# Interleaving of the second top-k selection with the dense expert loop, and staggering of the four gathered-expert blocks

A Trainium2 kernel in Tile, reviewed for correctness before it was run.

## The reference

~~~python
import math
import jax, jax.numpy as jnp
from jax import lax
import numpy as np
D_MODEL = 1024
BATCH = 1
SEQ = 1024
DEPTH = 1
CHUNK = 64
Q_BLOCK = 128
EPS = 1e-6
DIFF_HEADS = 8
DIFF_DH = 64
DIFF_W = DIFF_HEADS * 2 * DIFF_DH
CH_HEADS = 8
CH_DH = 64
CH_W = CH_HEADS * CH_DH
CH_LEFT = 8
REL_CLIP = 128
PEER_HEADS = 8
PEER_NKEYS = 128
PEER_NEXP = PEER_NKEYS * PEER_NKEYS
PEER_DKEY = 128
PEER_TOPK = 16
PEER_BLOCK = 128
IN_SIZES = (DIFF_W, DIFF_W, DIFF_W, CH_W, CH_W, CH_W, D_MODEL, D_MODEL)
IN_COLS = sum(IN_SIZES)
IN_SPLITS = tuple(int(s) for s in np.cumsum(IN_SIZES)[:-1])
kernel_name = "hybrid_diffattn_chunkattn_peer"
def rmsnorm(x, w):
    xf = x.astype(jnp.float32)
    y = xf * lax.rsqrt(jnp.mean(xf * xf, axis=-1, keepdims=True) + EPS)
    return (y * w.astype(jnp.float32)).astype(x.dtype)
def alibi_slopes(n_heads):
    return jnp.exp2(-8.0 * jnp.arange(1, n_heads + 1, dtype=jnp.float32) / n_heads)
def diff_attention(q, k, v, lq1, lk1, lq2, lk2, subln_w, lam_init):
    B, S = q.shape[0], q.shape[1]
    nqb = S // Q_BLOCK
    f32 = jnp.float32
    lam = (jnp.exp(jnp.sum(lq1.astype(f32) * lk1.astype(f32)))
           - jnp.exp(jnp.sum(lq2.astype(f32) * lk2.astype(f32))) + lam_init)
    k1, k2 = k[..., 0, :], k[..., 1, :]
    qb = jnp.moveaxis(q.reshape(B, nqb, Q_BLOCK, DIFF_HEADS, 2, DIFF_DH), 1, 0)
    slopes = alibi_slopes(DIFF_HEADS)
    kpos = jnp.arange(S, dtype=jnp.int32)
    scale = DIFF_DH ** -0.5
    def block(args):
        qblk, bi = args
        qpos = bi * Q_BLOCK + jnp.arange(Q_BLOCK, dtype=jnp.int32)
        dist = jnp.abs(qpos[:, None] - kpos[None, :]).astype(f32)
        bias = -slopes[:, None, None] * dist
        allowed = (kpos[None, :] // CHUNK) <= (qpos[:, None] // CHUNK)
        def probs(qq, kk):
            s = jnp.einsum('bqhd,bkhd->bhqk', qq, kk).astype(f32) * scale + bias
            return jax.nn.softmax(jnp.where(allowed, s, -jnp.inf), axis=-1)
        a = probs(qblk[..., 0, :], k1) - lam * probs(qblk[..., 1, :], k2)
        return jnp.einsum('bhqk,bkhe->bqhe', a.astype(v.dtype), v)
    o = lax.map(block, (qb, jnp.arange(nqb, dtype=jnp.int32)))
    o = jnp.moveaxis(o, 0, 1).reshape(B, S, DIFF_HEADS, 2 * DIFF_DH)
    o = rmsnorm(o, subln_w) * (1.0 - lam_init)
    return o.reshape(B, S, DIFF_W)
def chunk_attention(q, k, v, rel_table):
    B, S = q.shape[0], q.shape[1]
    nc = S // CHUNK
    band = (CH_LEFT + 1) * CHUNK
    f32 = jnp.float32
    qc = q.reshape(B, nc, CHUNK, CH_HEADS, CH_DH)
    pad = ((0, 0), (CH_LEFT * CHUNK, 0), (0, 0), (0, 0))
    kp = jnp.pad(k, pad).reshape(B, nc + CH_LEFT, CHUNK, CH_HEADS, CH_DH)
    vp = jnp.pad(v, pad).reshape(B, nc + CH_LEFT, CHUNK, CH_HEADS, CH_DH)
    kb = jnp.concatenate([kp[:, j:j + nc] for j in range(CH_LEFT + 1)], axis=2)
    vb = jnp.concatenate([vp[:, j:j + nc] for j in range(CH_LEFT + 1)], axis=2)
    r = jnp.arange(band, dtype=jnp.int32)
    qi = jnp.arange(CHUNK, dtype=jnp.int32)
    rel = qi[:, None] - r[None, :] + CH_LEFT * CHUNK
    bias = rel_table[:, jnp.clip(rel, -REL_CLIP, REL_CLIP) + REL_CLIP].astype(f32)
    valid = (jnp.arange(nc, dtype=jnp.int32)[:, None] * CHUNK - CH_LEFT * CHUNK + r[None, :]) >= 0
    s = jnp.einsum('bcqhd,bckhd->bhcqk', qc, kb).astype(f32) * (CH_DH ** -0.5) + bias[:, None]
    s = jnp.where(valid[:, None, :], s, -jnp.inf)
    p = jax.nn.softmax(s, axis=-1)
    o = jnp.einsum('bhcqk,bckhd->bcqhd', p.astype(v.dtype), vb)
    return o.reshape(B, S, CH_W)
def peer(xn, wq, keys, u, v):
    B, S, D = xn.shape
    xt = xn.reshape(-1, PEER_BLOCK, D)
    f32 = jnp.float32
    def block(xb):
        q = (xb @ wq).reshape(PEER_BLOCK, PEER_HEADS, 2, PEER_DKEY // 2)
        s1 = jnp.einsum('thd,hnd->thn', q[:, :, 0], keys[:, 0]).astype(f32)
        s2 = jnp.einsum('thd,hnd->thn', q[:, :, 1], keys[:, 1]).astype(f32)
        v1, i1 = lax.top_k(s1, PEER_TOPK)
        v2, i2 = lax.top_k(s2, PEER_TOPK)
        cand = (v1[..., :, None] + v2[..., None, :]).reshape(PEER_BLOCK, PEER_HEADS, PEER_TOPK * PEER_TOPK)
        sc, ci = lax.top_k(cand, PEER_TOPK)
        e = (jnp.take_along_axis(i1, ci // PEER_TOPK, axis=-1) * PEER_NKEYS
             + jnp.take_along_axis(i2, ci % PEER_TOPK, axis=-1))
        g = jax.nn.softmax(sc, axis=-1)
        ue = u[e]
        ve = v[e]
        hid = jnp.einsum('thkd,td->thk', ue, xb).astype(f32)
        a = (jax.nn.gelu(hid, approximate=False) * g).astype(xb.dtype)
        return jnp.einsum('thk,thkd->td', a, ve)
    return lax.map(block, xt).reshape(B, S, D)
def setup_inputs(seed: int = 0) -> dict:
    key = jax.random.key(seed)
    ks = jax.random.split(key, 20)
    n = jax.random.normal
    f32 = jnp.float32
    L, D = DEPTH, D_MODEL
    return {
        "x": n(ks[0], (BATCH, SEQ, D), f32),
        "norm1_w": 1.0 + 0.02 * n(ks[1], (L, D), f32),
        "w_in": n(ks[2], (L, D, IN_COLS), f32) * D ** -0.5,
        "b_gate": 0.01 * n(ks[3], (L, 2 * D), f32),
        "diff_lq1": 0.1 * n(ks[4], (L, DIFF_DH), f32),
        "diff_lk1": 0.1 * n(ks[5], (L, DIFF_DH), f32),
        "diff_lq2": 0.1 * n(ks[6], (L, DIFF_DH), f32),
        "diff_lk2": 0.1 * n(ks[7], (L, DIFF_DH), f32),
        "diff_subln_w": 1.0 + 0.02 * n(ks[8], (L, 2 * DIFF_DH), f32),
        "chunk_rel_bias": 0.1 * n(ks[9], (L, CH_HEADS, 2 * REL_CLIP + 1), f32),
        "w_branch_diff": n(ks[10], (L, DIFF_W, D), f32) * DIFF_W ** -0.5,
        "w_branch_chunk": n(ks[11], (L, CH_W, D), f32) * CH_W ** -0.5,
        "w_out": n(ks[12], (L, D, D), f32) * D ** -0.5,
        "norm2_w": 1.0 + 0.02 * n(ks[13], (L, D), f32),
        "peer_wq": n(ks[14], (L, D, PEER_HEADS * PEER_DKEY), f32) * D ** -0.5,
        "peer_keys": n(ks[15], (L, PEER_HEADS, 2, PEER_NKEYS, PEER_DKEY // 2), f32) * (PEER_DKEY // 2) ** -0.5,
        "peer_u": n(ks[16], (L, PEER_NEXP, D), f32) * D ** -0.5,
        "peer_v": n(ks[17], (L, PEER_NEXP, D), f32) * D ** -0.5,
        "final_norm_w": 1.0 + 0.02 * n(ks[18], (D,), f32),
    }
def reference(x, norm1_w, w_in, b_gate, diff_lq1, diff_lk1, diff_lq2, diff_lk2, diff_subln_w,
              chunk_rel_bias, w_branch_diff, w_branch_chunk, w_out, norm2_w, peer_wq, peer_keys,
              peer_u, peer_v, final_norm_w):
    B, S, D = x.shape
    h = x
    for l in range(DEPTH):
        lam_init = 0.8 - 0.6 * math.exp(-0.3 * l)
        xn = rmsnorm(h, norm1_w[l])
        proj = xn @ w_in[l]
        qd, kd, vd, qc, kc, vc, gd, gc = jnp.split(proj, IN_SPLITS, axis=-1)
        o_d = diff_attention(qd.reshape(B, S, DIFF_HEADS, 2, DIFF_DH),
                             kd.reshape(B, S, DIFF_HEADS, 2, DIFF_DH),
                             vd.reshape(B, S, DIFF_HEADS, 2 * DIFF_DH),
                             diff_lq1[l], diff_lk1[l], diff_lq2[l], diff_lk2[l], diff_subln_w[l], lam_init)
        o_c = chunk_attention(qc.reshape(B, S, CH_HEADS, CH_DH), kc.reshape(B, S, CH_HEADS, CH_DH),
                              vc.reshape(B, S, CH_HEADS, CH_DH), chunk_rel_bias[l])
        g_d = jax.nn.sigmoid(gd + b_gate[l, :D])
        g_c = jax.nn.sigmoid(gc + b_gate[l, D:])
        merged = g_d * (o_d @ w_branch_diff[l]) + g_c * (o_c @ w_branch_chunk[l])
        h = h + merged @ w_out[l]
        h = h + peer(rmsnorm(h, norm2_w[l]), peer_wq[l], peer_keys[l], peer_u[l], peer_v[l])
    return rmsnorm(h, final_norm_w)
_drawn_inputs = setup_inputs
def setup_inputs(seed=0):
    import zlib
    import numpy as np
    out = dict(_drawn_inputs(seed))
    spreads = {}
    factors = {'norm1_w': 3.607,
     'b_gate': 8.0,
     'diff_lk1': 4.352,
     'diff_lq2': 4.58,
     'diff_subln_w': 6.741,
     'chunk_rel_bias': 8.0,
     'norm2_w': 8.0,
     'peer_wq': 4.093,
     'peer_keys': 4.087,
     'peer_u': 4.519,
     'peer_v': 4.069,
     'final_norm_w': 2.907}
    for name, (base, spread) in spreads.items():
        noise = np.random.default_rng([zlib.crc32(name.encode()), seed]).standard_normal(out[name].shape)
        drawn = base * np.exp(spread * noise) if base else spread * noise
        out[name] = __import__('jax').numpy.asarray(drawn.astype(out[name].dtype))
    for name, factor in factors.items():
        out[name] = (out[name] * factor).astype(out[name].dtype)
    return out
~~~

## The kernel before

This version passed the check below.

Parts that the change does not touch are left out, as marked.

~~~python
from contextlib import ExitStack
import concourse.bass as bass
import concourse.tile as tile
from concourse import mybir
from concourse._compat import with_exitstack
F32 = mybir.dt.float32
F32R = mybir.dt.float32r
BF16 = mybir.dt.bfloat16
I32 = mybir.dt.int32
U32 = mybir.dt.uint32
AF = mybir.ActivationFunctionType
OP = mybir.AluOpType
P = 128
D = 1024
S = 1024
NB = S // P
KC = D // P
H = 8
EPS = 1e-6
BIG = 1.0e30
LAM_INIT = 0.2
TK = 16
NCH = 128
QD, KD, VD, QC, KCT, VC, GATE = 0, 8, 16, 24, 28, 32, 36
GROUPS = [[0, 1], [2, 3, 4, 5, 6, 7]]
DBLK = [2, 3, 4, 5]
SBLK = [0, 1, 6, 7]
ND = len(DBLK)
DT = ND * P
VBUFS = 4
RBUFS = 2
ABUFS = 4
TB = 32
JG = 4
PBUFS = 4
LAG = 1
GLAG = 2
GACT = 2
W1N = 46
HALVES = (slice(0, 64), slice(64, 128))
WBUFS = 3
GBUFS = 5
def weave(main, n, *sides):
    at = [0] * len(sides)
    i = 0
    for _ in main:
        i += 1
        for k, (g, m) in enumerate(sides):
            while at[k] < m * min(i, n) // n:
                next(g, None)
                at[k] += 1
    for g, _ in sides:
        for _ in g:
            pass
def chain(*gens):
    for g in gens:
        yield from g
@with_exitstack
def layer_kernel(ctx, tc, x, w1, w_in, b_gate, lq1, lk1, lq2, lk2, subln, rel,
                 w_bd, w_bc, w_out, w2, wq, keyst, u, v, ut, wf, identd, dmd, iotad, out):
    nc = tc.nc
    PSUM = bass.MemoryType.PSUM
    con = ctx.enter_context(tc.tile_pool(name="con", bufs=1))
    gp = ctx.enter_context(tc.tile_pool(name="gath", bufs=GBUFS))
    sms = ctx.enter_context(tc.tile_pool(name="sms", bufs=2))
    wp = ctx.enter_context(tc.tile_pool(name="wp", bufs=2))
    yza = ctx.enter_context(tc.tile_pool(name="yza", bufs=1))
    tkp = ctx.enter_context(tc.tile_pool(name="tkp", bufs=1))
    drp = ctx.enter_context(tc.tile_pool(name="dr", bufs=1, space=bass.MemoryType.DRAM))
    def load(pool, shape, src, name):
        t = pool.tile(shape, F32, name=name)
        nc.sync.dma_start(t, src)
        return t
    ident = load(con, [P, P], identd, "ident")
    iota = con.tile([P, P], F32, name="iota")
    sub = con.tile([P, 1], F32, name="sub")
    hbg = con.tile([P, 16], F32, name="hbg")
    w1c = load(con, [P, KC], w1, "w1c")
    iotaj = con.tile([P, TK, TK], BF16, name="iotaj")
    xn2d = [drp.tile([P, D], F32, name=f"xn2d{b}") for b in range(NB)]
    hd = [drp.tile([P, D], F32, name=f"hd{b}") for b in range(NB)]
    gdr = [drp.tile([P, NCH, TB], F32, name=f"gdr{i}") for i in range(DT // TB)]
    rst = {}
    ond = [drp.tile([P, 4 * P], F32, name=f"ond{h}") for h in range(H)]
    ocd = [drp.tile([P, 4 * P], F32, name=f"ocd{h}") for h in range(4)]
    cst = con.tile([P, 3], F32, name="cst")
    for i, c in enumerate((EPS, -0.5 * EPS, 1.5)):
        nc.vector.memset(cst[:, i:i + 1], c)
    def rsqrt(pool, ss, n, inv):
        m = ss.shape[0]
        kw = {} if n == 1 else {"bufs": 1}
        r0 = pool.tile([P, n], F32, name="nr0", tag=f"nr0{n}", **kw)[:m, :n]
        hm = pool.tile([P, n], F32, name="nhm", tag=f"nhm{n}", **kw)[:m, :n]
        q = pool.tile([P, n], F32, name="nq", tag=f"nq{n}", **kw)[:m, :n]
        r = pool.tile([P, n], F32, name="nr", tag=f"nr{n}", **kw)[:m, :n]
        nc.scalar.activation(hm, ss, AF.Identity, bias=cst[:m, 1:2], scale=-0.5 * inv)
        nc.scalar.activation(r0, ss, AF.Abs_reciprocal_sqrt, bias=cst[:m, 0:1], scale=inv)
        nc.scalar.activation(q, r0, AF.Square)
        if n == 1:
            nc.scalar.activation(q, q, AF.Identity, bias=cst[:m, 2:3], scale=hm)
            nc.scalar.activation(r, q, AF.Copy, scale=r0)
        else:
            nc.vector.tensor_mul(q, q, hm)
            nc.vector.scalar_tensor_tensor(r, q, 1.5, r0, op0=OP.add, op1=OP.mult)
        return r
    def split(raw, hi, lo):
        nc.scalar.copy(hi, raw)
        nc.vector.tensor_sub(lo, raw, hi.bitcast(F32))
    def mm3(o, w, xx, K):
        last = 3 * K - 1
# ... lines 111 to 116 left out
    fc = fstack.enter_context(tc.tile_pool(name="fcon", bufs=1))
    sm = fstack.enter_context(tc.tile_pool(name="sm", bufs=4))
    psp = fstack.enter_context(tc.tile_pool(name="ps", bufs=2, space=PSUM))
    dm = fc.tile([P, S], F32, name="dm")
    nlam = fc.tile([P, 1], F32, name="nlam")
    nbias = fc.tile([P, H, 256], F32, name="nbias")
    far = fc.tile([P, 384], F32, name="far")
    def setup():
# ... lines 125 to 132 left out
        for i, (a, b) in enumerate(((lq1, lk1), (lq2, lk2))):
            ta = sm.tile([P, 64], F32, name="lama", tag="lama", bufs=1)
            tb = sm.tile([P, 64], F32, name="lamb", tag="lamb", bufs=1)
            nc.sync.dma_start(ta, a.to_broadcast([P, 64]))
            nc.sync.dma_start(tb, b.to_broadcast([P, 64]))
            sacc = fc.tile([P, 1], F32, name=f"lams{i}")
            nc.vector.scalar_tensor_tensor(ta, ta, 1.0, tb, op0=OP.mult, op1=OP.mult, accum_out=sacc)
            e = fc.tile([P, 1], F32, name=f"lame{i}")
            nc.scalar.activation(e, sacc, AF.Exp)
            es.append(e)
        nc.vector.tensor_sub(nlam, es[1], es[0])
        nc.vector.tensor_scalar(nlam, nlam, -LAM_INIT, None, op0=OP.add)
        nc.vector.memset(far, 0.0)
        nc.vector.memset(far[64:128, 0:64], BIG)
        tfd = drp.tile([H, P, 384], F32, name="tfd")
        for h in range(0, H, 2):
            rb = gp.tile([P, D], F32, name="rb", tag="ge")[:, :768].rearrange("p (h f) -> p h f", h=2)
            nc.sync.dma_start(rb[:, :, 127:384], bass.AP(tensor=rel.tensor, offset=rel.offset + 257 * h,
                                                         ap=[[0, P], [257, 2], [1, 257]]))
            cb = sm.tile([P, 2], F32, name="cb", tag="cb")
# ... lines 153 to 158 left out
    def wtile(src, K=KC):
        raw = wp.tile([P, KC, P], F32, name="wr", tag="wr", bufs=WBUFS)[:, :K, :]
        nc.sync.dma_start(raw, src)
        hi = wp.tile([P, KC, P], F32R, name="wh", tag="wh")[:, :K, :]
        lo = wp.tile([P, KC, P], F32R, name="wl", tag="wl")[:, :K, :]
        split(raw, hi, lo)
        return hi, lo
    def transposes(srcs):
        o = psp.tile([P, 512], F32, name="tr", tag="tr")
# ... lines 168 to 173 left out
    def norm1(gi, xp):
        T = len(GROUPS[gi]) * P
        xh = xp.tile([P, KC, T], F32R, name="xh", tag="xh")
        xl = xp.tile([P, KC, T], F32R, name="xl", tag="xl")
        for i, b in enumerate(GROUPS[gi]):
            xt = wp.tile([P, KC, P], F32, name="xt", tag="wr", bufs=WBUFS).rearrange("p a b -> p (a b)")
            nc.sync.dma_start(xt, x[b * P:(b + 1) * P, :])
            xs = wp.tile([P, KC, P], F32, name="xs", tag="wl").rearrange("p a b -> p (a b)")
            ss = sm.tile([P, 1], F32, name="ss", tag="ss")
# ... lines 183 to 185 left out
            for g in range(2):
                o = transposes([xs[:, (4 * g + j) * P:(4 * g + j + 1) * P] for j in range(4)])
                for j in range(4):
# ... lines 189 to 192 left out
                    nc.vector.scalar_tensor_tensor(lo, oj, w1c[:, c:c + 1], hi.bitcast(F32), op0=OP.mult, op1=OP.subtract)
            yield
        dn[gi].x = (xh, xl)
    class Dense:
        def __init__(self, gi, stp):
            self.gi = gi
            self.stp = stp
            self.x = None
            T = self.T = len(GROUPS[gi]) * P
            for dst, n, nm in ((kd, 8, "kd"), (qd, 8, "qd"), (kc, 4, "kc"), (qc, 4, "qc"), (gd, 16, "gd")):
                dst[gi] = [drp.tile([P, T], F32, name=f"{nm}{gi}_{i}") for i in range(n)]
            vd[gi] = [drp.tile([T, P], F32, name=f"vd{gi}_{i}") for i in range(8)]
            vc[gi] = [drp.tile([T, P], F32, name=f"vc{gi}_{i}") for i in range(4)]
# ... lines 206 to 217 left out
        def upto(self, n):
            while self.done < min(n, len(self.steps)):
                self.steps[self.done]()
                self.done += 1
        def run(self):
            while self.done < len(self.steps):
                self.upto(self.done + 1)
                yield
        def proj(self, ct):
            w = wtile(w_in[ct])
            for c in range(0, self.T, 512):
                n = min(512, self.T - c)
                o = psp.tile([P, 512], F32, name="mm", tag="mm")[:, :n]
                mm3(o, w, [t[:, :, c:c + n] for t in self.x], KC)
                yield c, n // P, o
        def stage(self, n):
            return self.stp.tile([P, 512], F32, name="st", tag="st", bufs=3)[:, :n * P]
# ... lines 235 to 252 left out
    def attention(wk, LM, gi, blocks, tr, need, put_d, put_c):
        nb = len(blocks)
        T = nb * P
        t0 = (blocks[0] - GROUPS[gi][0]) * P
        def kv_load(ksrc, vsrc, qsrc, kb0):
            kt = wk.tile([P, LM], F32, name="kt", tag="kt")
            vt = wk.tile([P, LM // P, P], F32, name="vt", tag="vt")
            qt = wk.tile([P, T], F32, name="qt", tag="qt")
            for g2 in range(gi + 1):
                ob = GROUPS[g2][0]
                s0 = max(kb0, ob)
                e0 = min(blocks[-1] + 1, ob + len(GROUPS[g2]))
                if s0 >= e0:
                    continue
                nc.sync.dma_start(kt[:, (s0 - kb0) * P:(e0 - kb0) * P], ksrc[g2][:, (s0 - ob) * P:(e0 - ob) * P])
                nc.sync.dma_start(vt[:, s0 - kb0:e0 - kb0, :],
                                  vsrc[g2][(s0 - ob) * P:(e0 - ob) * P, :].rearrange("(n p) f -> p n f", p=P))
            nc.sync.dma_start(qt, qsrc[:, t0:t0 + T])
            return kt, vt, qt
        def sc_tile():
            return psp.tile([P, 512], F32, name="sc", tag="sc", bufs=3)
        def pv_tile():
            return psp.tile([P, 512], F32, name="pv", tag="pv", bufs=1)
        ssh = wk.tile([P, H * nb], F32, name="ssh", tag="ssh")
        ohs = {}
        scr = wk.tile([P, P], BF16, name="scr", tag="scr", bufs=1)
        kv = {}
        def softmax_in(todo):
            mns = [None] * len(todo)
            for n in range(len(todo[0][2])):
                os = []
# ... lines 284 to 288 left out
                for i, (q, k, pieces, pt, scale) in enumerate(todo):
                    k0, k1, bias = pieces[n]
                    d = k0 - pieces[0][0]
                    mn = sm.tile([P, 1], F32, name="mn", tag="mn", bufs=8)
                    nc.vector.tensor_tensor_reduce(pt[:, d:d + k1 - k0], os[i][:, :k1 - k0], bias, scale,
                                                   3.0e38 if mns[i] is None else mns[i], OP.add, OP.min, mn)
                    mns[i] = mn
            zs = []
            for i, (q, k, pieces, pt, scale) in enumerate(todo):
                d = pieces[-1][1] - pieces[0][0]
                z = sm.tile([P, 1], F32, name="z", tag="z", bufs=8)
# ... lines 300 to 302 left out
        def pv(pt, n, vt, v0):
            o = pv_tile()
            for c in range(0, n, 4):
                c1 = min(n, c + 4)
                t = transposes([pt[:, j * P:(j + 1) * P] for j in range(c, c1)])
                aT = wk.tile([P, min(4, LM // P), P], F32, name="aT", tag="aT", bufs=3)
# ... lines 309 to 312 left out
        def diff_a(h, i, qb):
# ... lines 314 to 320 left out
            pm = [wk.tile([P, LM], F32, name=f"p{m}", tag="p", bufs=PBUFS) for m in range(2)]
            Z = softmax_in([(qt[rs, i * P:(i + 1) * P], kt[rs], pieces, pt, 2.0 ** -(h + 1))
                            for rs, pt in zip(HALVES, pm)])
            rz1 = sm.tile([P, 1], F32, name="rz1", tag="rz1")
            rz2 = sm.tile([P, 1], F32, name="rz2", tag="rz2")
            f = sm.tile([P, 1], F32, name="f", tag="f")
# ... lines 327 to 330 left out
            if i % tr == 0:
                ohs[h] = wk.tile([P, tr, P], F32, name="oh", tag="oh")
# ... lines 333 to 342 left out
        def diff_end():
            r = rsqrt(sm, ssh, nb * H, 1.0 / P)
            t = psp.tile([P, 512], F32, name="tr", tag="tr")
            nc.tensor.transpose(t[:nb * H, :P], r, ident)
            rt = wk.tile([nb * H, P], F32, name="rt", tag="rt", bufs=1)
            nc.scalar.copy(rt, t[:nb * H, :P])
            rd = drp.tile([nb * H, P], F32, name=f"rst{blocks[0]}")
# ... lines 350 to 353 left out
        def chunk_a(hp, i, qb):
# ... lines 355 to 358 left out
            if i % tr == 0:
                och[hp] = wk.tile([P, tr, P], F32, name="och", tag="oh")
# ... lines 361 to 365 left out
            pts = [wk.tile([P, LM], F32, name=f"pc{m}", tag="p", bufs=PBUFS) for m in range(2)]
# ... lines 367 to 375 left out
            for z in softmax_in(todo):
                rz = sm.tile([P, 1], F32, name="rz", tag="rzc", bufs=8)
# ... lines 378 to 391 left out
        for h in range(H):
            for i, qb in enumerate(blocks):
                push(diff_a(h, i, qb))
                yield
        n = 0
        for hp in range(4):
            for i, qb in enumerate(blocks):
                push(chunk_a(hp, i, qb))
                n += 1
                if n == LAG + 1:
                    diff_end()
                yield
        while pend:
            pend.pop(0)()
    def merge(mp, gi, blocks, yz, on, ocx):
        nb = len(blocks)
        T = nb * P
        t0 = (blocks[0] - GROUPS[gi][0]) * P
        tg = blocks[0] * P
        def mm(src, xx, K=KC):
            w = wp.tile([P, KC, P], F32, name="wr", tag="wr", bufs=WBUFS)[:, :K, :]
            nc.sync.dma_start(w, src)
            o = psp.tile([P, 512], F32, name="mm", tag="mm")[:, :T]
# ... lines 415 to 417 left out
        rb = mp.tile([P, KC, T], F32, name="rb", tag="xr")
# ... lines 419 to 421 left out
        w2b = mp.tile([P, D], F32, name="w2b", tag="w2b")
        nc.sync.dma_start(w2b, w2.to_broadcast([P, D]))
        mT = mp.tile([P, KC, T], F32, name="mT", tag="mT")
        xr = mp.tile([P, nb, D], F32, name="xr", tag="xr")
        nc.sync.dma_start(xr, x[tg:tg + T, :].rearrange("(n p) f -> p n f", p=P))
        for c in range(KC):
            g12 = mp.tile([P, 2 * T], F32, name="g12", tag="gq", bufs=2)
# ... lines 429 to 435 left out
            nc.vector.tensor_add(mT[:, c, :], g1, g2)
            yield
        keyT = yz.tile([P, H, P], F32, name="keyT", tag="z")
        nc.sync.dma_start(keyT, keyst)
        for c in range(KC):
            o = mm(w_out[c], mT)
            s = mp.tile([P, T], F32, name="st", tag="st", bufs=2)
# ... lines 443 to 445 left out
            nc.vector.tensor_add(dst, dst, cols4(t, nb))
            yield
        x2 = yz.tile([P, KC, T], F32, name="x2", tag="y")
        for i, b in enumerate(blocks):
            xs = mp.tile([P, D], F32, name="xs", tag="mT")
            ss = sm.tile([P, 1], F32, name="ss", tag="ss")
            nc.sync.dma_start(hd[b], xr[:, i, :])
            nc.scalar.activation(xs, xr[:, i, :], AF.Square, accum_out=ss)
            r = rsqrt(sm, ss, 1, 1.0 / D)
            nc.vector.scalar_tensor_tensor(xs, xr[:, i, :], r, w2b, op0=OP.mult, op1=OP.mult)
            nc.sync.dma_start(xn2d[b], xs)
            for g in range(2):
                o = transposes([xs[:, (4 * g + j) * P:(4 * g + j + 1) * P] for j in range(4)])
                nc.scalar.copy(x2[:, 4 * g:4 * g + 4, i * P:(i + 1) * P], cols4(o, 4))
            yield
        for b in blocks:
            top1[b] = (tkp.tile([P, 2, H, TK], F32, name="vv", tag="vv", bufs=2),
                       tkp.tile([P, 2, H, TK], U32, name="iu", tag="iu", bufs=2))
        for h in range(H):
            o = mm(wq[h], x2)
            s = mp.tile([P, T], F32, name="st", tag="st", bufs=2)
            nc.scalar.copy(s, o)
            q = mp.tile([P, 2 * T], F32, name="qs", tag="gq", bufs=2)
            for m in range(2):
                o = psp.tile([P, 512], F32, name="sc", tag="sc", bufs=3)
# ... lines 471 to 474 left out
            for m in range(2):
                for i, b in enumerate(blocks):
                    k = m * nb + i
                    top16(q[:, k * P:(k + 1) * P], top1[b][0][:, m, h, :], top1[b][1][:, m, h, :])
            yield
    top1 = {}
    def top16(src, val, idx):
# ... lines 482 to 486 left out
    def choose(yz, b):
        def pt(shape, name, dt=F32):
            return tkp.tile(shape, dt, name=name, tag="tk" + name)
        vv, iu = top1[b]
        cand = yz.tile([P, H, 112], F32, name="cand", tag="z")
# ... lines 492 to 494 left out
        nc.vector.tensor_tensor(cand[:, :, 64:112].rearrange("p h (a b) -> p h a b", a=12),
                                vv[:, 0, :, 4:16].unsqueeze(3).to_broadcast([P, H, 12, 4]),
                                vv[:, 1, :, 0:4].unsqueeze(2).to_broadcast([P, H, 12, 4]), op=OP.add)
        yield
        sv = pt([P, H, TK], "sv")
        ci = pt([P, H, TK], "ci", U32)
        for h in range(H):
            top16(cand[:, h], sv[:, h, :], ci[:, h, :])
            if h % 2:
                yield
        pf = pt([P, H, TK], "pf")
        nc.scalar.copy(pf, ci)
        s4u = pt([P, H, TK], "s4u", U32)
        s2u = pt([P, H, TK], "s2u", U32)
        nc.vector.tensor_scalar(s4u, ci, 4, None, op0=OP.logical_shift_right)
        nc.vector.tensor_scalar(s2u, ci, 2, None, op0=OP.logical_shift_right)
        s4 = pt([P, H, TK], "s4")
        s2 = pt([P, H, TK], "s2")
# ... lines 513 to 520 left out
        nc.vector.tensor_sub(pos[:, 1], pf, s4)
        yield
        sel = con.tile([P, 2, H, TK], F32, name="sel", tag="sel", bufs=2)
        HH = H // 2
        for m in range(2):
            for hs in (slice(0, HH), slice(HH, H)):
                ohib = yz.tile([P, 2, HH, TK, TK], BF16, name="ohib", tag="y")
# ... lines 528 to 533 left out
                while n > 1:
                    nc.vector.tensor_add(oh[:, :, 0:n, :], oh[:, :, 0:n, :], oh[:, :, n:2 * n, :])
                    n //= 2
                nc.vector.tensor_add(sel[:, m, hs], oh[:, :, 0, :], oh[:, :, 1, :])
            yield
        g = con.tile([P, H, TK], F32, name="g", tag=f"g{b}" if b in SBLK else "g")
        nc.vector.tensor_sub(g, sv, sv[:, :, 0:1].to_broadcast([P, H, TK]))
# ... lines 541 to 545 left out
        if b in DBLK:
            it4 = con.tile([P, 4, P], F32, name="it4", tag="it4", bufs=2)
            t = transposes([sel[:, 0].rearrange("p a b -> p (a b)"), sel[:, 1].rearrange("p a b -> p (a b)"),
                            g.rearrange("p a b -> p (a b)")])
            nc.scalar.copy(it4[:, 0:3, :], cols4(t, 3))
            nc.scalar.activation(it4[:, 3, :], t[:, 2 * P:3 * P], AF.Copy, scale=-1.0)
            dsel[b] = it4
        if b in SBLK:
            ef = pt([P, H, TK], "row")
            nc.vector.scalar_tensor_tensor(ef, sel[:, 0], 128.0, sel[:, 1], op0=OP.mult, op1=OP.add)
            ei = con.tile([P, H * TK], I32, name="ei", tag=f"ei{b}")
            nc.vector.tensor_copy(ei, ef.rearrange("p a b -> p (a b)"))
            idx_of[b] = (ei, g)
        yield
    def gates(gk, segs):
        pend = []
        gst = None
        for k0 in segs:
            it4 = dsel[DBLK[k0]]
            for t in range(0, P, 4):
                if t % TB == 0:
                    gst = gk.tile([P, NCH, TB], F32, name="gst", tag="gst", bufs=2)
                o2 = gk.tile([P, 4, P], F32, name="o2", tag="o2", bufs=GLAG + 1)
                nc.vector.tensor_tensor(o2, iota.unsqueeze(1).to_broadcast([P, 4, P]),
                                        it4[:, 1, t:t + 4].unsqueeze(2).to_broadcast([P, 4, P]), op=OP.is_equal)
                o1 = gk.tile([P, 4, P], F32, name="o1", tag="o1", bufs=GLAG + 1)
                for k in range(4):
                    tk = slice(t + k, t + k + 1)
                    if k < GACT:
                        sq = gk.tile([P, P], F32, name="sq", tag="sq", bufs=2)
                        nc.scalar.activation(sq, iota, AF.Square, bias=it4[:, 0, tk], scale=-1.0)
                        nc.scalar.activation(o1[:, k, :], sq, AF.Relu, bias=it4[:, 2, tk], scale=it4[:, 3, tk])
                    else:
                        nc.vector.tensor_scalar(o1[:, k, :], iota, it4[:, 0, tk], it4[:, 2, tk],
                                                op0=OP.is_equal, op1=OP.mult)
                def later(n=k0 * P + t, t=t, o1=o1, o2=o2, gst=gst):
                    o = psp.tile([P, 512], F32, name="gg", tag="tr")
                    for k in range(4):
                        nc.tensor.matmul(o[:, k * P:(k + 1) * P], o2[:, k, :], o1[:, k, :], start=True, stop=True)
                    tt = t % TB
                    nc.scalar.copy(gst[:, :, tt:tt + 4].rearrange("p i t -> p t i"), cols4(o, 4))
                    if tt == TB - 4:
                        nc.sync.dma_start(gdr[n // TB], gst)
                pend.append(later)
                if len(pend) > GLAG:
                    pend.pop(0)()
                yield
        for f in pend:
            f()
    def dense_experts():
        T = DT
        with ExitStack() as st:
            dk = st.enter_context(tc.tile_pool(name="dk", bufs=2))
            smd = st.enter_context(tc.tile_pool(name="smd", bufs=2))
            xh = dk.tile([P, KC, T], F32R, name="x2h", bufs=1)
            xl = dk.tile([P, KC, T], F32R, name="x2l", bufs=1)
            with tc.tile_pool(name="dps0", bufs=2, space=PSUM) as pt:
                for i, b in enumerate(DBLK):
                    xs = wp.tile([P, KC, P], F32, name="xd", tag="wr", bufs=WBUFS).rearrange("p a b -> p (a b)")
                    nc.sync.dma_start(xs, xn2d[b])
                    for g in range(2):
                        o = pt.tile([P, 512], F32, name="trd", tag="trd")
                        for j in range(4):
                            nc.tensor.transpose(o[:, j * P:(j + 1) * P], xs[:, (4 * g + j) * P:(4 * g + j + 1) * P], ident)
                        dst = (slice(None), slice(4 * g, 4 * g + 4), slice(i * P, (i + 1) * P))
                        split(cols4(o, 4), xh[dst], xl[dst])
            pd = st.enter_context(tc.tile_pool(name="dps", bufs=1, space=PSUM))
            acc = [[pd.tile([P, 512], F32, name=f"acc{i}{hf}") for hf in range(2)] for i in range(3)]
            rest = dk.tile([P, D], F32, name="rest", bufs=1)
            nc.sync.dma_start(rest, hd[DBLK[3]])
            def second(j, a, b):
                for x, y in ((0, 0), (0, 1), (1, 0)):
                    kw = dict(start=(j == 0 and x == y), stop=(j == NCH - 1 and x == 1))
                    for i in range(3):
                        for hf in range(2):
                            nc.tensor.matmul(acc[i][hf], a[x][:, i * P:(i + 1) * P], b[y][:, hf * 512:hf * 512 + 512], **kw)
            def fourth(hf, chunks):
                o = pd.tile([P, 512], F32, name="acc3", tag="acc3")
                cs = slice(hf * 512, hf * 512 + 512)
                todo = [(a[x], b[y]) for _, a, b in chunks for x, y in ((0, 0), (0, 1), (1, 0))]
                for n, (aa, bb) in enumerate(todo):
                    nc.tensor.matmul(o, aa[:, 3 * P:4 * P], bb[:, cs], start=(n == 0), stop=(n == len(todo) - 1))
                nc.vector.tensor_add(rest[:, cs], rest[:, cs], o)
            def sums(chunks):
                two = len(chunks) == 2
                if two:
                    fourth(0, chunks)
                second(*chunks[-1])
                if two:
                    fourth(1, chunks)
                    chunks.clear()
            chunks = []
            new = None
            for j in range(NCH):
                uw = wtile(ut[j])
                vr = dk.tile([P, D], F32, name="vr", tag="vr", bufs=RBUFS)
                nc.sync.dma_start(vr, v[j * P:(j + 1) * P, :])
                vh = dk.tile([P, D], F32R, name="vh", tag="vh", bufs=VBUFS)
                vl = dk.tile([P, D], F32R, name="vl", tag="vl", bufs=VBUFS)
                for hf in range(2):
                    cs = slice(hf * 512, hf * 512 + 512)
                    split(vr[:, cs], vh[:, cs], vl[:, cs])
                if j % JG == 0:
                    gj = dk.tile([P, T // TB, JG, TB], F32, name="gj", tag="gj")
                    for i in range(T // TB):
                        nc.sync.dma_start(gj[:, i], gdr[i][:, j:j + JG, :])
                ph = pd.tile([P, 512], F32, name="ph", tag="ph")
                mm3(ph, uw, (xh, xl), KC)
                ge = dk.tile([P, T], F32, name="ge", tag="ge")
                nc.scalar.activation(ge, ph, AF.Gelu)
                nc.vector.tensor_mul(ge.rearrange("p (n t) -> p n t", t=TB), ge.rearrange("p (n t) -> p n t", t=TB),
                                     gj[:, :, j % JG, :])
                ah = dk.tile([P, T], F32R, name="ah", tag="ah", bufs=ABUFS)
                al = dk.tile([P, T], F32R, name="al", tag="al", bufs=ABUFS)
                split(ge, ah, al)
                if new:
                    chunks.append(new)
                    sums(chunks)
                new = (j, (ah, al), (vh, vl))
            def last(tag, src):
                t = wp.tile([P, KC, P], F32, name="last", tag=tag).rearrange("p a b -> p (a b)")
                nc.sync.dma_start(t, src)
                return t
            hxs = [last("wh", hd[b]) for b in DBLK[:2]]
            wfb = last("wl", wf.to_broadcast([P, D]))
            chunks.append(new)
            sums(chunks)
            for i, b in enumerate(DBLK):
                hx = rest
                if i < 3:
                    if i < 2:
                        hx = hxs[i]
                    else:
                        hx = dk.tile([P, D], F32, name="hx", tag="vr", bufs=RBUFS)
                        nc.sync.dma_start(hx, hd[b])
                    for hf in range(2):
                        dst = hx[:, hf * 512:(hf + 1) * 512]
                        nc.vector.tensor_add(dst, dst, acc[i][hf])
                sq = wp.tile([P, KC, P], F32, name="sq", tag="wr", bufs=WBUFS).rearrange("p a b -> p (a b)")
                final(hx, sq, smd, b * P, wfb)
    def final(acc, sq, pool, t0, wfb):
        n = acc.shape[0]
        ss = pool.tile([P, 1], F32, name="ssf", tag="ssf")[:n]
        nc.scalar.activation(sq, acc, AF.Square, accum_out=ss)
        r = rsqrt(pool, ss, 1, 1.0 / D)
        nc.vector.scalar_tensor_tensor(acc, acc, r, wfb[:n], op0=OP.mult, op1=OP.mult)
        nc.sync.dma_start(out[t0:t0 + n, :], acc)
    def experts(b):
        ei, g = idx_of[b]
        K = P
        xs = gp.tile([P, D], F32, name="xs2", tag="xs2", bufs=1)
        nc.sync.dma_start(xs, xn2d[b])
        acc = gp.tile([P, D], F32, name="acc", tag="acc", bufs=1)
        nc.sync.dma_start(acc, hd[b])
        g = g.rearrange("p a b -> p (a b)")
        hid = gp.tile([P, P], F32, name="hid", tag="hid", bufs=1)[:, :K]
        junk = gp.tile([P, D], BF16, name="junk", tag="junk", bufs=1)
        def gather(src, k):
            t = gp.tile([P, D], F32, name="ge", tag="ge")
            nc.gpsimd.indirect_dma_start(out=t, out_offset=None, in_=src,
                                         in_offset=bass.IndirectOffsetOnAxis(ap=ei[:, k:k + 1], axis=0))
            return t
        for k in range(K):
            t = gather(u, k)
            nc.vector.scalar_tensor_tensor(junk, t, 1.0, xs, op0=OP.mult, op1=OP.mult, accum_out=hid[:, k:k + 1])
        a = gp.tile([P, P], F32, name="a", tag="a", bufs=1)[:, :K]
        nc.scalar.activation(a, hid, AF.Gelu)
        nc.vector.tensor_mul(a, a, g)
        for k in range(K):
            t = gather(v, k)
            nc.vector.scalar_tensor_tensor(acc, t, a[:, k:k + 1], acc, op0=OP.mult, op1=OP.add)
        wfb = gp.tile([P, D], F32, name="wfb", tag="ge")
        nc.sync.dma_start(wfb, wf.to_broadcast([P, D]))
        final(acc, junk, sms, b * P, wfb)
    dn = [None, None]
    ons = {}
    def outputs(yz, T):
        return (yz.tile([P, KC, T], F32, name="on", tag="y"), yz.tile([P, 4, T], F32, name="ocx", tag="z"))
    def att_one(wk, b, yz):
        on, ocx = ons[b] = outputs(yz, P)
        yield from attention(wk, 2 * P, 0, [b], 1, lambda h: dn[0].upto(3 * h + 3),
                             lambda h, i, t: nc.scalar.activation(on[:, h, :], t, AF.Copy, scale=sub),
                             lambda h, i, t: nc.scalar.copy(ocx[:, h, :], t))
    def att_pair(wk, k, yz):
        on, ocx = ons[k] = outputs(yz, 2 * P)
        yield from attention(wk, (2 * k + 2) * P, 1, [2 * k, 2 * k + 1], 2, lambda h: dn[1].upto(3 * h + 3),
                             lambda h, i, t: nc.scalar.activation(on[:, h, :], t, AF.Copy, scale=sub),
                             lambda h, i, t: nc.scalar.copy(ocx[:, h, :], t))
    def att_rest(wk):
        def put(dst, i, t, scale):
            s = wk.tile([P, 2 * P], F32, name="oT", tag="oT")
            nc.scalar.activation(s, t, AF.Copy, scale=scale)
            nc.sync.dma_start(dst[:, i * P:(i + 2) * P], s)
        yield from attention(wk, S, 1, [4, 5, 6, 7], 2, lambda h: None,
                             lambda h, i, t: put(ond[h], i, t, sub),
                             lambda h, i, t: put(ocd[h], i, t, 1.0))
    def mop(k, mp, yz):
        on, ocx = outputs(yz, 2 * P)
        cs = slice((k - 2) * 2 * P, (k - 1) * 2 * P)
        for dst, src in ((on, ond), (ocx, ocd)):
            for h in range(len(src)):
                nc.sync.dma_start(dst[:, h, :], src[h][:, cs])
        yield from merge(mp, 1, [2 * k, 2 * k + 1], yz, on, ocx)
    def sel(blocks, yz):
        for b in sorted(blocks, key=lambda b: b not in DBLK):
            yield from choose(yz, b)
    def run(g):
        for _ in g:
            pass
    def pool(name):
        return tc.tile_pool(name=name, bufs=1)
    def wpool(name):
        return tc.tile_pool(name=name, bufs=2)
    with pool("x1") as x1, pool("stp") as stp:
        dn[1] = Dense(1, stp)
        dn[0] = Dense(0, stp)
        with pool("yz1") as yz1, wpool("at0") as wk:
            with pool("x0") as x0:
                run(norm1(0, x0))
                dn[0].upto(3)
                setup()
                dn[0].upto(6)
                weave(att_one(wk, 0, yza), 13, (dn[0].run(), 46))
            with pool("mp0") as mp:
                weave(merge(mp, 0, [0], yza, *ons[0]), 25, (att_one(wk, 1, yz1), 13))
                run(sel([0], yza))
                weave(merge(mp, 0, [1], yz1, *ons[1]), 25, (norm1(1, x1), 6))
            run(sel([1], yz1))
        with wpool("at1") as wk:
            dn[1].upto(6)
            weave(att_pair(wk, 1, yza), 25, (dn[1].run(), 46))
    with pool("yzb") as yzb, pool("mp") as mp:
        d1 = [k for k in range(ND) if DBLK[k] < 4]
        d2 = [k for k in range(ND) if DBLK[k] >= 4]
        with wpool("at2") as wk:
            weave(att_rest(wk), 49, (chain(merge(mp, 1, [2, 3], yza, *ons[1]), sel([2, 3], yza)), W1N))
        with pool("gk") as gk:
            weave(mop(2, mp, yzb), 26, (gates(gk, d1), 32 * len(d1)))
            weave(mop(3, mp, yza), 26, (chain(sel([4, 5], yzb), gates(gk, d2)), 18 + 32 * len(d2)))
    fstack.close()
    run(sel([6, 7], yza))
    dense_experts()
    for b in SBLK:
        experts(b)
def kernel(**inputs):
    import numpy as _np
    import concourse.bacc as _bacc
    import concourse.tile as _tile
    from concourse import mybir as _mybir
    from concourse.bass_utils import run_bass_kernel_spmd as _run
    i = {k: _np.asarray(a) for k, a in inputs.items()}
    def tiles(w):
        k, n = w.shape
        return w.reshape(k // 128, 128, n // 128, 128).transpose(2, 1, 0, 3)
    tok = _np.arange(128)[:, None]
    pos = _np.arange(1024)[None, :] - 896
    dmask = _np.abs(tok - pos).astype(_np.float32)
    dmask[0:64, 960:1024] = 1.0e30
    arrs = [
        ("x", i["x"][0]),
        ("w1", i["norm1_w"][0].reshape(8, 128).T),
        ("w_in", tiles(i["w_in"][0])),
        ("b_gate", i["b_gate"][0].reshape(16, 128).T),
        ("lq1", i["diff_lq1"]), ("lk1", i["diff_lk1"]), ("lq2", i["diff_lq2"]), ("lk2", i["diff_lk2"]),
        ("subln", i["diff_subln_w"].reshape(128, 1)),
        ("rel", i["chunk_rel_bias"][0][:, ::-1]),
        ("w_bd", tiles(i["w_branch_diff"][0])), ("w_bc", tiles(i["w_branch_chunk"][0])),
        ("w_out", tiles(i["w_out"][0])),
        ("w2", i["norm2_w"]),
        ("wq", tiles(i["peer_wq"][0])),
        ("keyst", i["peer_keys"][0].transpose(1, 3, 0, 2).reshape(128, 8, 128)),
        ("u", i["peer_u"][0]), ("v", i["peer_v"][0]),
        ("ut", i["peer_u"][0].reshape(128, 128, 8, 128).transpose(0, 3, 2, 1)),
        ("wf", i["final_norm_w"].reshape(1, 1024)),
        ("ident", _np.eye(128, dtype=_np.float32)),
        ("dm", dmask),
        ("iota", _np.tile(_np.arange(128, dtype=_np.float32), (128, 1))),
    ]
    nc = _bacc.Bacc("TRN2", target_bir_lowering=False, num_devices=1)
    arrays, args = {}, []
    for name, a in arrs:
        a = _np.ascontiguousarray(a)
        arrays[f"in_{name}_dram"] = a
        args.append(nc.dram_tensor(f"in_{name}_dram", a.shape, _mybir.dt.from_np(a.dtype), kind="ExternalInput").ap())
    args.append(nc.dram_tensor("out_0_dram", (1024, 1024), _mybir.dt.float32, kind="ExternalOutput").ap())
# ... lines 831 to 835 left out
~~~

## The change

The change hides the selection for blocks 6 and 7 inside the dense expert loop by advancing it three steps per trip, where it had run alone before the loop. It turns `experts` into a generator with two yield points, so that the u-gathers of block 6 are issued in the middle of the v-gathers of block 1 and the gather queue stays fed across the block boundary. The `acc` load moves behind the first yield so that its single buffer is not claimed early. The `wp` pool is opened after `yza` and `tkp`, and the split of `vr` becomes one full-width call.

~~~diff
--- before.py
+++ after.py
@@ -62,11 +62,11 @@
     PSUM = bass.MemoryType.PSUM
     con = ctx.enter_context(tc.tile_pool(name="con", bufs=1))
     gp = ctx.enter_context(tc.tile_pool(name="gath", bufs=GBUFS))
     sms = ctx.enter_context(tc.tile_pool(name="sms", bufs=2))
-    wp = ctx.enter_context(tc.tile_pool(name="wp", bufs=2))
     yza = ctx.enter_context(tc.tile_pool(name="yza", bufs=1))
     tkp = ctx.enter_context(tc.tile_pool(name="tkp", bufs=1))
+    wp = ctx.enter_context(tc.tile_pool(name="wp", bufs=2))
     drp = ctx.enter_context(tc.tile_pool(name="dr", bufs=1, space=bass.MemoryType.DRAM))
     def load(pool, shape, src, name):
         t = pool.tile(shape, F32, name=name)
         nc.sync.dma_start(t, src)
@@ -591,9 +591,9 @@
                     pend.pop(0)()
                 yield
         for f in pend:
             f()
-    def dense_experts():
+    def dense_experts(side, per):
         T = DT
         with ExitStack() as st:
             dk = st.enter_context(tc.tile_pool(name="dk", bufs=2))
             smd = st.enter_context(tc.tile_pool(name="smd", bufs=2))
@@ -641,11 +641,9 @@
                 vr = dk.tile([P, D], F32, name="vr", tag="vr", bufs=RBUFS)
                 nc.sync.dma_start(vr, v[j * P:(j + 1) * P, :])
                 vh = dk.tile([P, D], F32R, name="vh", tag="vh", bufs=VBUFS)
                 vl = dk.tile([P, D], F32R, name="vl", tag="vl", bufs=VBUFS)
-                for hf in range(2):
-                    cs = slice(hf * 512, hf * 512 + 512)
-                    split(vr[:, cs], vh[:, cs], vl[:, cs])
+                split(vr, vh, vl)
                 if j % JG == 0:
                     gj = dk.tile([P, T // TB, JG, TB], F32, name="gj", tag="gj")
                     for i in range(T // TB):
                         nc.sync.dma_start(gj[:, i], gdr[i][:, j:j + JG, :])
@@ -661,8 +659,10 @@
                 if new:
                     chunks.append(new)
                     sums(chunks)
                 new = (j, (ah, al), (vh, vl))
+                for _ in range(per):
+                    next(side, None)
             def last(tag, src):
                 t = wp.tile([P, KC, P], F32, name="last", tag=tag).rearrange("p a b -> p (a b)")
                 nc.sync.dma_start(t, src)
                 return t
@@ -694,10 +694,8 @@
         ei, g = idx_of[b]
         K = P
         xs = gp.tile([P, D], F32, name="xs2", tag="xs2", bufs=1)
         nc.sync.dma_start(xs, xn2d[b])
-        acc = gp.tile([P, D], F32, name="acc", tag="acc", bufs=1)
-        nc.sync.dma_start(acc, hd[b])
         g = g.rearrange("p a b -> p (a b)")
         hid = gp.tile([P, P], F32, name="hid", tag="hid", bufs=1)[:, :K]
         junk = gp.tile([P, D], BF16, name="junk", tag="junk", bufs=1)
         def gather(src, k):
@@ -707,12 +705,17 @@
             return t
         for k in range(K):
             t = gather(u, k)
             nc.vector.scalar_tensor_tensor(junk, t, 1.0, xs, op0=OP.mult, op1=OP.mult, accum_out=hid[:, k:k + 1])
+        yield
+        acc = gp.tile([P, D], F32, name="acc", tag="acc", bufs=1)
+        nc.sync.dma_start(acc, hd[b])
         a = gp.tile([P, P], F32, name="a", tag="a", bufs=1)[:, :K]
         nc.scalar.activation(a, hid, AF.Gelu)
         nc.vector.tensor_mul(a, a, g)
         for k in range(K):
+            if k == K // 2:
+                yield
             t = gather(v, k)
             nc.vector.scalar_tensor_tensor(acc, t, a[:, k:k + 1], acc, op0=OP.mult, op1=OP.add)
         wfb = gp.tile([P, D], F32, name="wfb", tag="ge")
         nc.sync.dma_start(wfb, wf.to_broadcast([P, D]))
@@ -782,12 +785,16 @@
         with pool("gk") as gk:
             weave(mop(2, mp, yzb), 26, (gates(gk, d1), 32 * len(d1)))
             weave(mop(3, mp, yza), 26, (chain(sel([4, 5], yzb), gates(gk, d2)), 18 + 32 * len(d2)))
     fstack.close()
-    run(sel([6, 7], yza))
-    dense_experts()
-    for b in SBLK:
-        experts(b)
+    dense_experts(sel([6, 7], yza), 3)
+    e0, e1, e6, e7 = (experts(b) for b in SBLK)
+    run(e0)
+    next(e1)
+    next(e1)
+    next(e6)
+    for e in (e1, e6, e7):
+        run(e)
 def kernel(**inputs):
     import numpy as _np
     import concourse.bacc as _bacc
     import concourse.tile as _tile
~~~

## The check

The check is the build for the chip, then a run in the instruction-level simulator with its race detector on. The run must end, and the outputs must be finite and agree with the reference within bounds. The ways it can end:

A. it passes
B. a data race: two accesses to the same memory (SBUF, PSUM or DRAM) that nothing orders, a PSUM bank conflict among them
C. a semaphore race: a wait that different increments can meet, or an increment or clear that is not ordered with a wait and can change what the wait sees
D. deadlock or hang: instructions wait on each other for ever, whether the build finds the cycle, the simulator stops, or the run times out
E. NaN or inf turns up in an output or on the way
F. wrong values: finite, but they differ from the reference by more than the check allows
G. a read of memory that was never written or still holds another tile's data, or an access out of bounds
H. the build refuses the kernel: no space, an operand or instruction that the hardware rules do not allow, or a check of the builder such as low-precision accumulation
I. the chip stops the program with an error

## The review, before the run

**Dense loop with the side generator.** `sel([6, 7], yza)` touches `tkp`, `yza` and `con`, all open for the whole kernel. The only `transposes` in the visible part of `choose` sits under `if b in DBLK`, and 6 and 7 are not there, so the closed `psp` is not used. The old code also ran this selection after `fstack.close()`. The old call `sel([4, 5], yzb)` was counted at 18 steps, so three per trip finishes in about six of 128 trips. `idx_of[6]` and `idx_of[7]` are therefore set before `experts` reads them. `dk` tiles share no tag with these pools. Safe.

**`split(vr, vh, vl)`.** Same bytes, same arithmetic, one pair of instructions instead of two. Safe.

**Pool order.** `wp` moves behind two pools that live equally long, so the total space is unchanged. Safe.

**Generators.** `e0, e1, e6, e7` bind `b` as an argument, and the bodies run lazily. Each block's two yields are consumed by `next` or `run`, so every block finishes and stores its output.

**Slots of `gp` in the staggered tail.** The emitted order is: all of e0; e1's u-phase; e1's v-gathers 0..63; e6's u-phase with 128 gathers; e1's v-gathers 64..127, `wfb` and `final`; then the rest of e6; then e7. Single-buffered tags across that overlap:
- `xs2`: e1's last read is in its u-phase, before e6 loads its own. Safe.
- `hid`: e1's last read is `nc.scalar.activation(a, hid, AF.Gelu)`, emitted before e6 starts. Safe.
- `acc` and `a`: e6 first writes them after its first yield, when e1 is finished. Safe.
- `junk`: not safe. It is allocated before the first yield with `bufs=1`, and it is used again at the very end by `final(acc, junk, sms, b * P, wfb)`, where `nc.scalar.activation(sq, acc, AF.Square, accum_out=ss)` writes it. e1's `junk` therefore stays live until e1's `final`. That call is emitted after e6's whole u-phase.

**Working out `junk`.**
1. e6's first `scalar_tensor_tensor(junk, t, 1.0, xs, ...)` is the first write of e6's `junk`. It needs the one slot, so it waits for e1's `final`.
2. e1's `final` reads `acc` after v-gathers 64..127, and `wfb` is also a `ge` tile. These 65 `ge` tiles come behind e6's 128 `ge` tiles in code order.
3. `ge` has `GBUFS = 5` slots. e6's gathers 0..4 need only `ei` and a free slot, so they take all five once e1's first half drains.
4. Each of those five is released only after the `scalar_tensor_tensor` that reads it, which is the instruction blocked in step 1. e6's gather 5 never gets a slot, so e1's gather 64 behind it never does either.

The cycle is e6 `junk` → e1 `final` → e1's `ge` tiles → e6's `ge` tiles → e6 `junk`. Other ready work may be reordered, but first writes within the `ge` tag keep code order, and e1's remaining vector work has no data. In the old code each block ended before the next began, so `junk` was always released in time.

**Races, NaN, values.** Tile derives the semaphores from the accesses, and no PSUM use changes. The `acc` load still follows the store of `hd[b]`. The arithmetic is the same apart from order across independent blocks.

The least trusted place is `junk` held by e1 across `next(e6)`. The slot cycle should be reported when the kernel is built, as a scheduling deadlock and not as a lack of space.

A 7%, B 1%, C 1%, D 86%, E 0.5%, F 1%, G 1.5%, H 1.5%, I 0.5%

Forecast: D

## The result

The version deadlocked.

~~~text
DeadlockException: Deadlock detected!
Tile acc_30346 (needed by I-30347, InstDMACopy from kernel.py::711) is waiting for a slot of tag 'acc' (without tag= or offset=, a tile's tag is its name) of pool 'gath' (bufs=1); all of that tag's slots are held by acc_29042.
Tile xs2_31006 (needed by I-31007, InstDMACopy from kernel.py::697) is waiting for a slot of tag 'xs2' (without tag= or offset=, a tile's tag is its name) of pool 'gath' (bufs=1); all of that tag's slots are held by xs2_29367.
Tile ge_29396 (needed by I-29399, InstDMACopy from kernel.py::703) is waiting for a slot of tag 'ge' (without tag= or offset=, a tile's tag is its name) of pool 'gath' (bufs=5); all of that tag's slots are held by ge_29371, ge_29376, ge_29381, ge_29386, ge_29391.
Tile junk_29370 (needed by I-29375, InstTensorScalarPtr from kernel.py::708) is waiting for a slot of tag 'junk' (without tag= or offset=, a tile's tag is its name) of pool 'gath' (bufs=1); all of that tag's slots are held by junk_28401.
If the tiles on a line above must be live at the same time, raise bufs= for their tag or give some of them another tag.
  line 838, in kernel: with _tile.TileContext(nc, schedule_with_timeline_sim=True) as tc:
~~~

## The repair

A later version passed the same check. Against the failing version:

~~~diff
--- before.py
+++ after.py
@@ -713,18 +713,19 @@
         nc.scalar.activation(a, hid, AF.Gelu)
         nc.vector.tensor_mul(a, a, g)
         for k in range(K):
             if k == K // 2:
                 yield
             t = gather(v, k)
             nc.vector.scalar_tensor_tensor(acc, t, a[:, k:k + 1], acc, op0=OP.mult, op1=OP.add)
         wfb = gp.tile([P, D], F32, name="wfb", tag="ge")
         nc.sync.dma_start(wfb, wf.to_broadcast([P, D]))
+        junk = gp.tile([P, D], BF16, name="junk", tag="junk", bufs=1)
         final(acc, junk, sms, b * P, wfb)
     dn = [None, None]
     ons = {}
     def outputs(yz, T):
         return (yz.tile([P, KC, T], F32, name="on", tag="y"), yz.tile([P, 4, T], F32, name="ocx", tag="z"))
     def att_one(wk, b, yz):
         on, ocx = ons[b] = outputs(yz, P)
         yield from attention(wk, 2 * P, 0, [b], 1, lambda h: dn[0].upto(3 * h + 3),
                              lambda h, i, t: nc.scalar.activation(on[:, h, :], t, AF.Copy, scale=sub),
~~~

## Why

The fault is the lifetime of one scratch tile in `experts`. `junk = gp.tile([P, D], BF16, name="junk", tag="junk", bufs=1)` is created before the u loop, written by every u trip, and written once more at the very end by `final(acc, junk, sms, b * P, wfb)`. There the write is `nc.scalar.activation(sq, acc, AF.Square, accum_out=ss)`. A tile is released only after its last accessor, so one block's `junk` occupies the single slot from its first u trip to its final norm.

Before the change each block was emitted whole, so every instruction needed to release that slot came before the next block in code order. The new tail calls `next(e1)` twice and then `next(e6)`. This puts block 6's u phase, with its own `junk`, between the two halves of block 1's v loop.

The tile numbers identify the blocks. A gather trip advances the count by 5, as ge_29371, ge_29376 and so on show.
- From junk_28401, one step and 128 trips give 28402 + 640 = 29042. acc_29042 is therefore the `acc` of the same block, whose v loop follows.
- Five numbers for that set-up and 64 trips (320) give 29367, which is xs2_29367. The holder stopped at `k == K // 2` and the next block began there. This is e1 paused and e6 starting.
- junk_29370 and ge_29371 are then e6's, and I-29375 at line 708 is the accumulate of e6's trip k = 0.
- ge_29371 to ge_29391 are trips 0 to 4, and ge_29396 is trip 5.

In code order the holder junk_28401 (e1) comes before the waiter junk_29370 (e6). The access that would release the holder, e1's Square, comes after all of e6's u phase. The cycle runs as follows.
1. e6's trip 0 accumulate waits for e1's `junk`.
2. e1's Square needs `acc` after v trips 64 to 127, and those need `ge` tiles.
3. Those `ge` tiles come after e6's 128 in code order, and first writes within a tag keep that order.
4. e6's five oldest `ge` tiles hold all `GBUFS = 5` slots, and none can be read while trip 0's accumulate is stuck. Trip 5's gather waits, and e1's gathers wait behind it.

The two remaining lines are consequences. acc_30346 (e6) waits for e1's acc_29042. xs2_31006, which the same counting places in e7, waits for e6's xs2_29367.

The repair is one line: a fresh `junk` tile created just before `final`. The u-phase tile now ends with the block's last u trip, so e6's `junk` gets the slot once e1's u phase is done. e1's second `junk` is first written after e6's u phase, which needs nothing further from e1. The order e1 u, e6 u, e1 final, e6 final is then free of a cycle. This cures the fault. Nothing is carried in `junk` from the u loop to `final`, which overwrites it, so values are unaffected. The repair has no unrelated lines.

Giving `junk` two buffers would also break this cycle, at 2 KiB more per partition. That is not run, and the evidence does not show whether the space exists. Nor does it show whether the staggering saves time.

## On a chip

No program reaches the chip, because the exception is raised while the kernel is being built, at the `TileContext` line that the message names. If the same slot waits were carried into a program, the engines would wait on each other for ever. That rests on the code order and the tool's list of holders, not on any run on a chip.

## The review in hindsight

The review was right, in letter and in mechanism. The deciding step was to go through the `bufs=1` tags of `gp` one at a time and ask for each when its last access is emitted relative to `next(e6)`. That separated `junk`, which `final` writes again, from `xs2` and `hid`, which end with the first half, and from `acc` and `a`, which e6 creates late.

It then closed the loop through the five `ge` slots. Its prediction that e6's gather 5 would find no slot matches ge_29396 in the message.

One refinement: the review's "These 65 `ge` tiles" include `wfb`, which does come behind e6's tiles as it says. The access that releases `junk` is the Square, and that does not read `wfb`, so the 64 v tiles alone are enough for the cycle.

## What to carry to other kernels

When a function becomes a generator so that two instances overlap, list every single-buffered tile and find its last access, including scratch handed to a helper at the end. If a tile's last access comes after the point where the other instance first writes the same tag, look for a second shared tag, such as a ring of gather buffers, that ties the first instance's finish to the second's progress. Scratch whose contents are not carried forward should be a new tile for each phase, so that its slot is released between phases.
